# Tail block on the tensor engine: when the last expert pair's output is folded into the PSUM sums

A Trainium2 kernel in raw Bass, reviewed for correctness before it was run.

## The reference

~~~python
import math, functools
import jax, jax.numpy as jnp
from jax import lax
import numpy as np
D_MODEL = 1024
BATCH = 1
SEQ = 512
DEPTH = 1
DEC_BATCH = 8
DEC_SEQ = 4
PAST_LEN = 1024
PAGE_SIZE = 128
EPS = 1e-6
SSD_HEAD_DIM = 64
SSD_INNER = D_MODEL
SSD_HEADS = SSD_INNER // SSD_HEAD_DIM
SSD_GROUPS = 4
SSD_HPG = SSD_HEADS // SSD_GROUPS
SSD_STATE = 128
SSD_CONV = 4
SSD_CHUNK = 128
SSD_CONV_DIM = SSD_INNER + 2 * SSD_GROUPS * SSD_STATE
ATT_HEADS = 8
ATT_HEAD_DIM = 128
ATT_KV_HEADS = 2
ATT_GROUP = ATT_HEADS // ATT_KV_HEADS
IDX_HEADS = 8
IDX_DIM = 64
TOPK_MAX = 256
Q_BLOCK = 128
N_BUCKETS = 32
MAX_DISTANCE = 128
SC_WIDTH = D_MODEL
SC_KERNEL = 3
N_EXPERT_GROUPS = 4
EXPERTS_PER_GROUP = 8
N_EXPERTS = N_EXPERT_GROUPS * EXPERTS_PER_GROUP
EXPERT_FF = 256
TOP_K_EXPERTS = 2
IN_SIZES = (SSD_INNER, SSD_CONV_DIM, SSD_HEADS,
            ATT_HEADS * ATT_HEAD_DIM, ATT_KV_HEADS * ATT_HEAD_DIM, ATT_KV_HEADS * ATT_HEAD_DIM,
            IDX_HEADS * IDX_DIM, IDX_DIM, IDX_HEADS,
            SC_WIDTH, SC_WIDTH, SC_WIDTH,
            3 * D_MODEL)
N_IN = sum(IN_SIZES)
kernel_name = "hybrid_ssd_dsa_shortconv_hmoe_step"
F32 = jnp.float32
def rms_norm(x, w):
    xf = x.astype(F32)
    y = xf * lax.rsqrt(jnp.mean(xf * xf, axis=-1, keepdims=True) + EPS)
    return (y * w.astype(F32)).astype(x.dtype)
def ada_modulation(c, w, b):
    m = jax.nn.silu(c) @ w + b
    return jnp.split(m[:, None, :], 6, axis=-1)
def causal_dwconv(u, prev, w):
    k = w.shape[0]
    n = u.shape[1]
    full = jnp.concatenate([prev.astype(u.dtype), u], axis=1)
    out = sum(full[:, i:i + n] * w[i] for i in range(k))
    return out, full[:, full.shape[1] - (k - 1):]
def t5_bucket(dist):
    n = jnp.maximum(dist, 0)
    max_exact = N_BUCKETS // 2
    large = max_exact + (jnp.log(jnp.maximum(n, 1).astype(F32) / max_exact)
                         / math.log(MAX_DISTANCE / max_exact) * (N_BUCKETS - max_exact)).astype(jnp.int32)
    large = jnp.minimum(large, N_BUCKETS - 1)
    return jnp.where(n < max_exact, n, large)
def ssd_scan(x, dt, a, bm, cm, h0, chunk):
    b, l, g, j, p = x.shape
    n = bm.shape[-1]
    c = l // chunk
    dt = dt.astype(F32)
    adt = (dt * a).reshape(b, c, chunk, g, j)
    xdt = (x.astype(F32) * dt[..., None]).reshape(b, c, chunk, g, j, p)
    bm = bm.astype(F32).reshape(b, c, chunk, g, n)
    cm = cm.astype(F32).reshape(b, c, chunk, g, n)
    cs = jnp.cumsum(adt, axis=2)
    causal = jnp.tril(jnp.ones((chunk, chunk), dtype=bool))
    seg = cs[:, :, :, None] - cs[:, :, None, :]
    decay_ls = jnp.exp(jnp.where(causal[None, None, :, :, None, None], seg, -jnp.inf))
    cb = jnp.einsum('bclgn,bcsgn->bclsg', cm, bm)
    y_diag = jnp.einsum('bclsgj,bcsgjp->bclgjp', cb[..., None] * decay_ls, xdt)
    decay_to_end = jnp.exp(cs[:, :, -1:] - cs)
    chunk_states = jnp.einsum('bcsgn,bcsgj,bcsgjp->bcgjpn', bm, decay_to_end, xdt)
    chunk_decay = jnp.exp(cs[:, :, -1])
    def step(h, inp):
        st, dec = inp
        return h * dec[..., None, None] + st, h
    h_final, h_in = lax.scan(step, h0.astype(F32),
                             (jnp.moveaxis(chunk_states, 1, 0), jnp.moveaxis(chunk_decay, 1, 0)))
    h_in = jnp.moveaxis(h_in, 0, 1)
    y_off = jnp.einsum('bclgn,bcgjpn,bclgj->bclgjp', cm, h_in, jnp.exp(cs))
    return (y_diag + y_off).reshape(b, l, g, j, p), h_final
def ssd_mixer(z, xbc, dt_raw, conv_prev, h0, conv_w, conv_b, dt_bias, a_log, d_skip, norm_w):
    b, l, _ = z.shape
    xbc, conv_new = causal_dwconv(xbc, conv_prev, conv_w)
    xbc = jax.nn.silu(xbc + conv_b)
    xs, bm, cm = jnp.split(xbc, [SSD_INNER, SSD_INNER + SSD_GROUPS * SSD_STATE], axis=-1)
    dt = jax.nn.softplus(dt_raw.astype(F32) + dt_bias.astype(F32))
    a = -jnp.exp(a_log.astype(F32))
    chunk = SSD_CHUNK if l % SSD_CHUNK == 0 else l
    xs5 = xs.reshape(b, l, SSD_GROUPS, SSD_HPG, SSD_HEAD_DIM)
    y, h_final = ssd_scan(xs5, dt.reshape(b, l, SSD_GROUPS, SSD_HPG), a.reshape(SSD_GROUPS, SSD_HPG),
                          bm.reshape(b, l, SSD_GROUPS, SSD_STATE), cm.reshape(b, l, SSD_GROUPS, SSD_STATE),
                          h0.reshape(b, SSD_GROUPS, SSD_HPG, SSD_HEAD_DIM, SSD_STATE), chunk)
    y = y + d_skip.astype(F32).reshape(SSD_GROUPS, SSD_HPG, 1) * xs5.astype(F32)
    gy = (y.reshape(b, l, SSD_INNER) * jax.nn.silu(z.astype(F32))).reshape(b, l, SSD_GROUPS, -1)
    gy = gy * lax.rsqrt(jnp.mean(gy * gy, axis=-1, keepdims=True) + EPS)
    out = (gy.reshape(b, l, SSD_INNER) * norm_w.astype(F32)).astype(z.dtype)
    return out, conv_new, h_final.reshape(b, SSD_HEADS, SSD_HEAD_DIM, SSD_STATE).astype(z.dtype)
def indexer_topk(qi, wi, ki, q_pos, k_pos, topk):
    s = jax.nn.relu(jnp.einsum('bqhd,bld->bqlh', qi, ki).astype(F32) * IDX_DIM ** -0.5)
    score = jnp.einsum('bqlh,bqh->bql', s, wi.astype(F32)) * IDX_HEADS ** -0.5
    score = jnp.where(k_pos[None, None, :] <= q_pos[None, :, None], score, -jnp.inf)
    _, idx = lax.top_k(score, topk)
    return idx
def attend_selected(q, k_sel, v_sel, key_pos, q_pos, rel_bias):
    b, nq = q.shape[:2]
    nsel = k_sel.shape[2]
    qg = q.reshape(b, nq, ATT_KV_HEADS, ATT_GROUP, ATT_HEAD_DIM)
    logits = jnp.einsum('bqhgd,bqnhd->bqhgn', qg, k_sel).astype(F32) * ATT_HEAD_DIM ** -0.5
    dist = q_pos[None, :, None] - key_pos
    bias = rel_bias[t5_bucket(dist)].astype(F32)
    bias = bias.reshape(b, nq, nsel, ATT_KV_HEADS, ATT_GROUP).transpose(0, 1, 3, 4, 2)
    valid = (dist >= 0)[:, :, None, None, :]
    p = jax.nn.softmax(jnp.where(valid, logits + bias, -jnp.inf), axis=-1).astype(v_sel.dtype)
    out = jnp.einsum('bqhgn,bqnhd->bqhgd', p, v_sel)
    return out.reshape(b, nq, ATT_HEADS * ATT_HEAD_DIM)
def dsa_prompt(q, k, v, qi, ki, wi, rel_bias):
    b, s = q.shape[:2]
    topk = min(TOPK_MAX, s // 4)
    nb = s // Q_BLOCK
    k_pos = jnp.arange(s, dtype=jnp.int32)
    take = jax.vmap(lambda arr, ix: arr[ix])
    def blk(args):
        i, qb, qib, wib = args
        q_pos = i * Q_BLOCK + jnp.arange(Q_BLOCK, dtype=jnp.int32)
        idx = indexer_topk(qib, wib, ki, q_pos, k_pos, topk)
        return attend_selected(qb, take(k, idx), take(v, idx), idx, q_pos, rel_bias)
    to_blocks = lambda a: a.reshape(b, nb, Q_BLOCK, *a.shape[2:]).swapaxes(0, 1)
    out = lax.map(blk, (jnp.arange(nb, dtype=jnp.int32), to_blocks(q), to_blocks(qi), to_blocks(wi)))
    return out.swapaxes(0, 1).reshape(b, s, ATT_HEADS * ATT_HEAD_DIM)
def dsa_sample(q, k, v, qi, ki, wi, cache_k, cache_v, cache_kidx, page_table, rel_bias):
    b, n_new = q.shape[:2]
    past = page_table.shape[1] * PAGE_SIZE
    total = past + n_new
    topk = min(TOPK_MAX, total // 4)
    q_pos = past + jnp.arange(n_new, dtype=jnp.int32)
    k_pos = jnp.arange(total, dtype=jnp.int32)
    ki_past = cache_kidx[page_table].reshape(b, past, IDX_DIM).astype(ki.dtype)
    idx = indexer_topk(qi, wi, jnp.concatenate([ki_past, ki], axis=1), q_pos, k_pos, topk)
    in_past = (idx < past)[..., None, None]
    pidx = jnp.minimum(idx, past - 1)
    phys = jax.vmap(lambda pt, ix: pt[ix])(page_table, pidx // PAGE_SIZE)
    off = pidx % PAGE_SIZE
    nidx = jnp.clip(idx - past, 0, n_new - 1)
    take = jax.vmap(lambda arr, ix: arr[ix])
    k_sel = jnp.where(in_past, cache_k[phys, off].astype(k.dtype), take(k, nidx))
    v_sel = jnp.where(in_past, cache_v[phys, off].astype(v.dtype), take(v, nidx))
    return attend_selected(q, k_sel, v_sel, idx, q_pos, rel_bias)
def hier_moe(h, wg, we, w_gate, w_up, w_down):
    b, l, _ = h.shape
    pg = jax.nn.softmax((h @ wg).astype(F32), axis=-1)
    g_sel = jnp.argmax(pg, axis=-1)
    pg_sel = jnp.max(pg, axis=-1)
    fine = (h @ we).astype(F32).reshape(b, l, N_EXPERT_GROUPS, EXPERTS_PER_GROUP)
    gidx = jnp.broadcast_to(g_sel[..., None, None], (b, l, 1, EXPERTS_PER_GROUP))
    pf = jax.nn.softmax(jnp.take_along_axis(fine, gidx, axis=2)[:, :, 0], axis=-1)
    top_p, top_i = lax.top_k(pf, TOP_K_EXPERTS)
    wts = pg_sel[..., None] * top_p / jnp.sum(top_p, axis=-1, keepdims=True)
    expert_id = g_sel[..., None] * EXPERTS_PER_GROUP + top_i
    combine = jnp.sum(jax.nn.one_hot(expert_id, N_EXPERTS, dtype=F32) * wts[..., None], axis=-2).astype(h.dtype)
    gate = jnp.einsum('bld,edf->blef', h, w_gate)
    up = jnp.einsum('bld,edf->blef', h, w_up)
    act = jax.nn.silu(gate) * up * combine[..., None]
    return jnp.einsum('blef,efd->bld', act, w_down)
def parallel_mixer(h, lw, attend, ssm_conv_prev, ssm_h0, sc_conv_prev):
    b, l, _ = h.shape
    split_at = np.cumsum(IN_SIZES)[:-1].tolist()
    (z, xbc, dt_raw, q, k, v, qi, ki, wi, gb, gc, hv, gate_logits) = jnp.split(h @ lw['w_in'], split_at, axis=-1)
    y_a, ssm_conv_new, ssm_h = ssd_mixer(z, xbc, dt_raw, ssm_conv_prev, ssm_h0, lw['ssm_conv_w'], lw['ssm_conv_b'],
                                         lw['ssm_dt_bias'], lw['ssm_a_log'], lw['ssm_d'], lw['ssm_norm_w'])
    k = k.reshape(b, l, ATT_KV_HEADS, ATT_HEAD_DIM)
    v = v.reshape(b, l, ATT_KV_HEADS, ATT_HEAD_DIM)
    y_b = attend(q.reshape(b, l, ATT_HEADS, ATT_HEAD_DIM), k, v, qi.reshape(b, l, IDX_HEADS, IDX_DIM), ki, wi)
    u, sc_conv_new = causal_dwconv(gc * hv, sc_conv_prev, lw['sc_conv_w'])
    y_c = gb * u
    g_a, g_b, g_c = jnp.split(jax.nn.sigmoid(gate_logits), 3, axis=-1)
    merged = g_a * (y_a @ lw['w_out_ssm']) + g_b * (y_b @ lw['w_out_att']) + g_c * (y_c @ lw['w_out_sc'])
    return merged @ lw['w_o'], (k, v, ki, ssm_h, ssm_conv_new, sc_conv_new)
def layer_forward(x, c, lw, attend, ssm_conv_prev, ssm_h0, sc_conv_prev):
    shift1, scale1, gate1, shift2, scale2, gate2 = ada_modulation(c, lw['ada_w'], lw['ada_b'])
    h = rms_norm(x, lw['norm1_w']) * (1 + scale1) + shift1
    mix, new_state = parallel_mixer(h, lw, attend, ssm_conv_prev, ssm_h0, sc_conv_prev)
    x = x + gate1 * mix
    h = rms_norm(x, lw['norm2_w']) * (1 + scale2) + shift2
    x = x + gate2 * hier_moe(h, lw['router_group_w'], lw['router_expert_w'], lw['exp_w_gate'], lw['exp_w_up'], lw['exp_w_down'])
    return x, new_state
def setup_inputs(seed: int = 0) -> dict:
    key = jax.random.key(seed)
    ks = iter(jax.random.split(key, 40))
    nrm = lambda shape, scale: jax.random.normal(next(ks), shape, F32) * scale
    n_pages = PAST_LEN // PAGE_SIZE
    n_pool = (DEC_BATCH * n_pages * 5) // 4
    page_table = jax.random.permutation(next(ks), n_pool)[:DEC_BATCH * n_pages].reshape(DEC_BATCH, n_pages).astype(jnp.int32)
    dt0 = jnp.exp(jax.random.uniform(next(ks), (DEPTH, SSD_HEADS)) * (math.log(0.1) - math.log(1e-3)) + math.log(1e-3))
    return {
        'x_prompt': nrm((BATCH, SEQ, D_MODEL), 1.0),
        'x_sample': nrm((DEC_BATCH, DEC_SEQ, D_MODEL), 1.0),
        'c_prompt': nrm((BATCH, D_MODEL), 1.0),
        'c_sample': nrm((DEC_BATCH, D_MODEL), 1.0),
        'cache_k': nrm((DEPTH, n_pool, PAGE_SIZE, ATT_KV_HEADS, ATT_HEAD_DIM), 1.0),
        'cache_v': nrm((DEPTH, n_pool, PAGE_SIZE, ATT_KV_HEADS, ATT_HEAD_DIM), 1.0),
        'cache_kidx': nrm((DEPTH, n_pool, PAGE_SIZE, IDX_DIM), 1.0),
        'state_ssm': nrm((DEPTH, DEC_BATCH, SSD_HEADS, SSD_HEAD_DIM, SSD_STATE), 0.3),
        'state_ssm_conv': nrm((DEPTH, DEC_BATCH, SSD_CONV - 1, SSD_CONV_DIM), 1.0),
        'state_sc_conv': nrm((DEPTH, DEC_BATCH, SC_KERNEL - 1, SC_WIDTH), 1.0),
        'page_table': page_table,
        'ada_w': nrm((DEPTH, D_MODEL, 6 * D_MODEL), 0.5 * D_MODEL ** -0.5),
        'ada_b': nrm((DEPTH, 6 * D_MODEL), 0.01),
        'norm1_w': 1.0 + nrm((DEPTH, D_MODEL), 0.01),
        'norm2_w': 1.0 + nrm((DEPTH, D_MODEL), 0.01),
        'w_in': nrm((DEPTH, D_MODEL, N_IN), D_MODEL ** -0.5),
        'ssm_conv_w': nrm((DEPTH, SSD_CONV, SSD_CONV_DIM), SSD_CONV ** -0.5),
        'ssm_conv_b': nrm((DEPTH, SSD_CONV_DIM), 0.01),
        'ssm_dt_bias': dt0 + jnp.log(-jnp.expm1(-dt0)),
        'ssm_a_log': jnp.log(jax.random.uniform(next(ks), (DEPTH, SSD_HEADS), minval=1.0, maxval=16.0)),
        'ssm_d': 1.0 + nrm((DEPTH, SSD_HEADS), 0.1),
        'ssm_norm_w': 1.0 + nrm((DEPTH, SSD_INNER), 0.01),
        'sc_conv_w': nrm((DEPTH, SC_KERNEL, SC_WIDTH), SC_KERNEL ** -0.5),
        'rel_bias': nrm((N_BUCKETS, ATT_HEADS), 0.5),
        'w_out_ssm': nrm((DEPTH, SSD_INNER, D_MODEL), SSD_INNER ** -0.5),
        'w_out_att': nrm((DEPTH, ATT_HEADS * ATT_HEAD_DIM, D_MODEL), (ATT_HEADS * ATT_HEAD_DIM) ** -0.5),
        'w_out_sc': nrm((DEPTH, SC_WIDTH, D_MODEL), SC_WIDTH ** -0.5),
        'w_o': nrm((DEPTH, D_MODEL, D_MODEL), D_MODEL ** -0.5),
        'router_group_w': nrm((DEPTH, D_MODEL, N_EXPERT_GROUPS), D_MODEL ** -0.5),
        'router_expert_w': nrm((DEPTH, D_MODEL, N_EXPERTS), D_MODEL ** -0.5),
        'exp_w_gate': nrm((DEPTH, N_EXPERTS, D_MODEL, EXPERT_FF), D_MODEL ** -0.5),
        'exp_w_up': nrm((DEPTH, N_EXPERTS, D_MODEL, EXPERT_FF), D_MODEL ** -0.5),
        'exp_w_down': nrm((DEPTH, N_EXPERTS, EXPERT_FF, D_MODEL), EXPERT_FF ** -0.5),
        'final_norm_w': 1.0 + nrm((D_MODEL,), 0.01),
    }
def reference(x_prompt, x_sample, c_prompt, c_sample, cache_k, cache_v, cache_kidx, state_ssm, state_ssm_conv,
              state_sc_conv, page_table, ada_w, ada_b, norm1_w, norm2_w, w_in, ssm_conv_w, ssm_conv_b, ssm_dt_bias,
              ssm_a_log, ssm_d, ssm_norm_w, sc_conv_w, rel_bias, w_out_ssm, w_out_att, w_out_sc, w_o,
              router_group_w, router_expert_w, exp_w_gate, exp_w_up, exp_w_down, final_norm_w):
    xp, xs = x_prompt, x_sample
    bp = xp.shape[0]
    prompt_rows = [[] for _ in range(6)]
    sample_rows = [[] for _ in range(6)]
    prompt_attn = functools.partial(dsa_prompt, rel_bias=rel_bias)
    for l in range(DEPTH):
        lw = {'ada_w': ada_w[l], 'ada_b': ada_b[l], 'norm1_w': norm1_w[l], 'norm2_w': norm2_w[l], 'w_in': w_in[l],
              'ssm_conv_w': ssm_conv_w[l], 'ssm_conv_b': ssm_conv_b[l], 'ssm_dt_bias': ssm_dt_bias[l],
              'ssm_a_log': ssm_a_log[l], 'ssm_d': ssm_d[l], 'ssm_norm_w': ssm_norm_w[l], 'sc_conv_w': sc_conv_w[l],
              'w_out_ssm': w_out_ssm[l], 'w_out_att': w_out_att[l], 'w_out_sc': w_out_sc[l], 'w_o': w_o[l],
              'router_group_w': router_group_w[l], 'router_expert_w': router_expert_w[l],
              'exp_w_gate': exp_w_gate[l], 'exp_w_up': exp_w_up[l], 'exp_w_down': exp_w_down[l]}
        xp, st_p = layer_forward(
            xp, c_prompt, lw, prompt_attn,
            jnp.zeros((bp, SSD_CONV - 1, SSD_CONV_DIM), xp.dtype),
            jnp.zeros((bp, SSD_HEADS, SSD_HEAD_DIM, SSD_STATE), xp.dtype),
            jnp.zeros((bp, SC_KERNEL - 1, SC_WIDTH), xp.dtype))
        sample_attn = functools.partial(dsa_sample, cache_k=cache_k[l], cache_v=cache_v[l], cache_kidx=cache_kidx[l],
                                        page_table=page_table, rel_bias=rel_bias)
        xs, st_s = layer_forward(xs, c_sample, lw, sample_attn, state_ssm_conv[l], state_ssm[l], state_sc_conv[l])
        for i in range(6):
            prompt_rows[i].append(st_p[i])
            sample_rows[i].append(st_s[i])
    y_prompt = rms_norm(xp, final_norm_w)
    y_sample = rms_norm(xs, final_norm_w)
    k_p, v_p, kidx_p, ssm_p, ssm_conv_p, sc_conv_p = [jnp.stack(r) for r in prompt_rows]
    k_s, v_s, kidx_s, ssm_s, ssm_conv_s, sc_conv_s = [jnp.stack(r) for r in sample_rows]
    return (y_prompt, y_sample, k_p, v_p, kidx_p, ssm_p, ssm_conv_p, sc_conv_p,
            k_s, v_s, kidx_s, ssm_s, ssm_conv_s, sc_conv_s)
_drawn_inputs = setup_inputs
def setup_inputs(seed=0):
    import zlib
    import numpy as np
    out = dict(_drawn_inputs(seed))
    spreads = {}
    factors = {'cache_k': 8.15,
     'cache_kidx': 3.376,
     'norm1_w': 4.181,
     'norm2_w': 7.771,
     'ssm_conv_b': 11.56,
     'ssm_d': 5.34,
     'ssm_norm_w': 21.919,
     'rel_bias': 3.667,
     'final_norm_w': 175.109}
    for name, (base, spread) in spreads.items():
        noise = np.random.default_rng([zlib.crc32(name.encode()), seed]).standard_normal(out[name].shape)
        drawn = base * np.exp(spread * noise) if base else spread * noise
        out[name] = __import__('jax').numpy.asarray(drawn.astype(out[name].dtype))
    for name, factor in factors.items():
        out[name] = (out[name] * factor).astype(out[name].dtype)
    return out
~~~

## The kernel before

This version passed the check below.

Parts that the change does not touch are left out, as marked.

~~~python
from collections import defaultdict
from contextlib import ExitStack
import numpy as np
import concourse.bass as bass
from concourse import mybir
F32 = mybir.dt.float32
I32 = mybir.dt.int32
U32 = mybir.dt.uint32
ACT = mybir.ActivationFunctionType
ALU = mybir.AluOpType
AX = mybir.AxisListType.X
P = 128
D = 1024
DC = D // P
SEQ = 512
QT = SEQ // P
NB, NS = 8, 4
NEW = NB * NS
NT = SEQ + NEW
HALF = NT // 2
NSEQ = 1 + NB
PAGE = 128
PAGES = 8
PAST = PAGE * PAGES
POOL = 80
KEYS = PAST + NEW
H_ATT, DH, KV = 8, 128, 2
GRP = H_ATT // KV
H_IDX, D_IDX = 8, 64
TOPK_P, TOPK_S = min(256, SEQ // 4), min(256, (PAST + NS) // 4)
H_SSD, P_SSD, N_SSD, G_SSD = 16, 64, 128, 4
HPG = H_SSD // G_SSD
XBC = 16
K_SSD, K_SC = 4, 3
SEG_P, SEG_S = K_SSD - 1 + SEQ, K_SSD - 1 + NS
W_XB = SEG_P + NB * SEG_S
SSEG_P, SSEG_S = K_SC - 1 + SEQ, K_SC - 1 + NS
W_SC = SSEG_P + NB * SSEG_S
NE, FF = 32, 256
NG, EPG = 4, 8
NP = NE // 2
CAP = 64
ROUNDS = -(-(SEQ + NB * NS) // CAP)
NO_ROW = 4 * NT
EPS = 1e-6
NEG_ADD = -1e30
NOT_KEY = -1e38
CHOSEN = -3e38
REL = 384
REL_TOP = 255
RING = 8
T_ADA = 0
T_KI = 16
T_QI = T_KI + 1
T_K = T_QI + 4
T_V = T_K + 2
T_Q = T_V + 2
T_Z = T_Q + 8
T_SHORT = T_Z + 48 + 32
T_MERGE = T_SHORT + 16
T_O = T_MERGE + 32
T_END = T_O + 8
# ... lines 63 to 66 left out
O_Z, O_XBC, O_DT, O_Q, O_K, O_V, O_QI, O_KI, O_WI, O_GB, O_GC, O_HV, O_GATE = (
# ... lines 68 to 106 left out
CONST_AT = {}
# ... lines 108 to 111 left out
CONST_W = _at
PARAM_AT = {}
# ... lines 114 to 120 left out
PARAM_W = _at
# ... lines 122 to 140 left out
def build(nc, ins, outs):
    ctx = ExitStack()
    with ctx:
        in_use = []
        def sem(name):
            in_use.append(nc.alloc_semaphore(name=name))
# ... lines 147 to 155 left out
        A = Arena(ctx.enter_context(nc.sbuf_tensor("arena", [P, size], F32)), size)
# ... lines 157 to 201 left out
        psum = ctx.enter_context(nc.psum_tensor("psum", [P, 8, 512], F32))
        pair = [psum[:, 2 * i:2 * i + 2, 0:HALF] for i in range(4)]
        QUARTERS = tuple((NEW * j, NEW) for j in range(4))
        QUARTER = NT // 4
# ... lines 206 to 221 left out
        rel_dram = nc.dram_tensor("rel_dram", [H_ATT, P, REL + 1], F32).ap()
        short_dram = nc.dram_tensor("short_dram", [8, P, NT], F32).ap()
# ... lines 224 to 319 left out
        cs_dram = nc.dram_tensor("cs_dram", [P, P], F32).ap()
        y_rows = nc.dram_tensor("y_rows", [2 * NT, D], F32).ap()
# ... lines 322 to 345 left out
        TWO = [(T_QI, qiT[:, 0:2, :]), (T_QI + 2, qiT[:, 2:4, :]), (T_K, kT)] + [
# ... lines 347 to 353 left out
        page_tab = ctx.enter_context(nc.sbuf_tensor("page_tab", [1, NB * PAGES], I32))
# ... lines 355 to 360 left out
        IDX_UNITS = [(qt, h) for qt in range(1, QT) for h in range(H_IDX)]
        IDX_AT = [6 * (j // 2) + 4 * (j % 2) for j in range(9)]
        s_kiout = sem("index_keys_out")
        s_smps, s_smout, s_kidup = sem("small_turned"), sem("small_out"), sem("index_keys_twice")
        KC = [(0, 512), (512, 512), (1024, NEW)]
        ROWS_BANK, TURN_BANK = (6, 7, 4, 5), (6, 6, 7, 4)
        with nc.Block() as block:
# ... lines 368 to 708 left out
            LX = W_XB - 3
            LS = W_SC - 2
# ... lines 711 to 726 left out
            FIRST_OUTS = outs_written[0]
# ... lines 728 to 731 left out
            A_UNITS = [(qt, h) for qt in range(QT) for h in range(H_ATT)]
            NU = len(A_UNITS)
            N_MAIN = 48
            A0 = 6
            N_SEVEN = 24
            XB_FIRST = 12
            Z_FIRST = 20
            XB_ROWS = [*range(4, 16), *range(4)]
# ... lines 740 to 748 left out
            CONVS = {34: 1, 36: 1, 38: 1, 39: 1, 40: 1, 41: 2, 42: 1, 43: 2, 44: 1, 45: 2, 46: 1, 47: 2}
# ... lines 750 to 1056 left out
            def _(dve):
# ... lines 1058 to 1174 left out
                PROMPT_ROUNDS = (3, 3, 2, 2, 2, 2, 2)
                NEW_ROUNDS = (3, 2, 2, 3, 2, 2, 3, 3, 3, 3, 2, 2, 2)
                N_NEW = len(PROMPT_ROUNDS) + len(NEW_ROUNDS)
# ... lines 1178 to 1224 left out
            LAST_OUTS = outs_written[0]
# ... lines 1226 to 1479 left out
        EARLY = 6
        early_x, early_b = A.at(a_x, 8, NT), A.at(a_xb + 12 * W_XB, 2 * EARLY - 8, NT)
        early = [early_x[:, i, :] for i in range(8)] + [early_b[:, i, :] for i in range(2 * EARLY - 8)]
        N_HALF = 4 * EARLY
# ... lines 1484 to 1493 left out
        C_UNITS = [(i, g) for i in range(QT) for g in range(G_SSD)]
        NCU = len(C_UNITS)
# ... lines 1496 to 1514 left out
        MADE_XDT, MADE_ARGS, MADE_DECAYED, MADE_MIX, MADE_Y = range(1, 6)
        NEW_TURNED, NEW_DECAYS, NEW_CARRIED, NEW_CB, NEW_OFF, NEW_Y = range(1, 7)
# ... lines 1517 to 1524 left out
        SPREAD = NB * (NEW + NS)
# ... lines 1526 to 1549 left out
        LATE = 8 - EARLY
        N_SEVEN = 8
        SWAPPED = (1, 0)
        T_SEVEN = T_MERGE + 16
# ... lines 1554 to 1583 left out
        with nc.Block() as block:
# ... lines 1585 to 2208 left out
            XG = 4
# ... lines 2210 to 2212 left out
            BLOCKS, SLOTS, LEAD = 3 * NP, 8, 4
# ... lines 2214 to 2220 left out
            W_BLK = 4 * D
# ... lines 2222 to 2260 left out
            NR = 5
            W_LG = NE + 8
# ... lines 2263 to 2297 left out
            h2_rows = nc.dram_tensor("h2_rows", [NT, D], F32).ap()
# ... lines 2299 to 2716 left out
                        if p == NP - 1:
                            down(r, p - 1)
                        gate_up(r, p)
                        if p + 1 < NP:
                            turn_x(r, p + 1)
                        if 0 < p < NP - 1:
                            down(r, p - 1)
                        turn_act(r, p)
                        if p == 4:
                            pe.wait_ge(s_oh, r * 4 + 2)
                            turn_slots(r, range(4))
                        if p == 5:
                            pe.wait_ge(s_oh, r * 4 + 3)
                            turn_slots(r, (4,))
                        if p == 9:
                            pe.wait_ge(s_oh, r * 4 + 4)
                            slots(r + 2, 0)
                            slots(r + 2, 1)
                    down(r, NP - 1)
                    pe.wait_ge(s_yo, r * NP + (NP + 1))
            @block.scalar
            def _(act):
                with act.Fori(0, rounds(act)) as r:
                    for p in range(NP):
                        k = p % 2
                        act.wait_ge(s_gu, r * NP + (p + 1 + LEAD))
                        act.activation(sil[:, k, :], psum[:, 2 + k, 0:FF], ACT.Silu).then_inc(s_silu12, 1)
                        act.wait_ge(s_aps, r * NP + (p + 1))
                        act.activation(actT[:, k, :], psum[:, 6, 0:2 * P], ACT.Copy).then_inc(s_asb, 1)
            @block.vector
            def _(dve):
                def mix(r, p):
                    k = p % 2
                    dve.wait_ge(s_silu12, r * NP + (p + 1))
                    dve.tensor_tensor(actb[:, k, :], sil[:, k, :], psum[:, 2 + k, FF:2 * FF],
                                      ALU.mult).then_inc(s_act, 1)
                def y_out(r, p):
                    k = p % 2
                    dve.wait_ge(s_dn, r * NP + (p + 1 + LEAD))
                    if k:
                        dve.wait_ge(scat[1], r * (8 * NP) + (p // 2 + 1) * 16)
                    elif p:
                        dve.wait_ge(scat[0], r * (8 * NP) + p // 2 * 16)
                    if p == 1:
                        dve.tensor_copy(tab_last, tab_i[:, NP - 1:NP])
                    dve.tensor_scalar(yst[:, k, :].rearrange("p (a n) -> p a n", n=512), psum[:, 4:6, :],
                                      wtab[:, p:p + 1], None, ALU.mult).then_inc(s_yo, 1)
                def one_hot_slots():
                    dve.tensor_tensor(slot_of, const("iota").unsqueeze(1).to_broadcast([P, 2 * NR, CAP]),
                                      rank.unsqueeze(2).to_broadcast([P, 2 * NR, CAP]),
                                      ALU.is_equal).then_inc(s_onehot, 1)
                def x_out(r, p):
                    dve.wait_ge(s_xps, r * NP + (p + XG + 1))
                    dve.tensor_tensor(xgT[:, p % 2, :].rearrange("p (c n) -> p c n", n=P),
                                      psum[:, 0:2, :].rearrange("p a (c n) -> p (a c) n", n=P),
                                      mods[:, 24:32, 0:1].to_broadcast([P, DC, P]), ALU.add).then_inc(s_xsb, 1)
                def last_slots(r):
                    tiles = [(i, P if i < 4 else NEW, e) for i in range(NR) for e in range(2)]
                    for i, m, e in tiles:
                        last = dve.tensor_scalar(tok_slot[i][0:m, CAP * e:CAP * e + CAP], slot_of[0:m, i, :],
                                                 of_last[0:m, i, e:e + 1], None, ALU.mult)
                    last.then_inc(s_oh, 1)
                    dve.wait_ge(s_oh, r * 4 + 1)
                    for i, m, e in tiles:
                        at = tok_slot[i][0:m, CAP * e:CAP * e + CAP]
                        last = dve.scalar_tensor_tensor(at, slot_of[0:m, NR + i, :], of_last[0:m, NR + i, e:e + 1], at,
                                                        ALU.mult, ALU.add)
                    last.then_inc(s_oh, 1)
                def places(n):
                    dve.wait_ge(s_tabps, n)
                    dve.tensor_scalar(tabf, psum[:, 7, 0:NP], float(NO_ROW), None, ALU.add).then_inc(s_tabf, 1)
                    dve.wait_ge(s_tabf, n)
                    dve.tensor_copy(tab_i, tabf).then_inc(s_tabi, 1)
                    dve.wait_ge(s_tabi, n)
                    dve.tensor_scalar(gat_i, tab_i, 1, None, ALU.logical_shift_right).then_inc(s_idx, 1)
                def weights(n):
                    dve.wait_ge(s_tabw, n)
                    dve.tensor_copy(wtab, psum[:, 7, NP:2 * NP]).then_inc(s_wtab, 1)
                    dve.wait_ge(s_wtab, n)
                link = link_of(dve, v_link12)
                bc = lambda a, *s: a.to_broadcast([P, *s])
                dve.wait_ge(s_hs11, 2)
                one_hot_slots()
                dve.wait_ge(s_rank, 2)
                link(dve.tensor_reduce(mx[:, 0:1], psum[:, 2, 0:NE], AX, ALU.max))
                link(dve.scalar_tensor_tensor(mx[:, 1:ROUNDS], const("iota")[:, 1:ROUNDS], float(CAP),
                                              bc(mx[:, 0:1], ROUNDS - 1), ALU.mult, ALU.is_lt))
                link(dve.tensor_reduce(mx[:, 0:1], mx[:, 1:ROUNDS], AX, ALU.add))
                link(dve.tensor_scalar(mx[:, 0:1], mx[:, 0:1], 1.0, None, ALU.add))
                dve.tensor_copy(rounds_i, mx[:, 0:1]).then_inc(s_slot, 1)
                dve.tensor_tensor(gexp, lg[:, :, NE:NE + NG], bc(g8[:, :, 0:1], NR, NG),
                                  ALU.subtract).then_inc(s_gi, 1)
                dve.tensor_tensor(p2, e8[:, :, 1], e8[:, :, 0], ALU.subtract).then_inc(s_pe2o, 1)
                places(1)
                dve.wait_ge(s_ge, 1)
                link(dve.tensor_reduce(gsum, gexp, AX, ALU.add))
                dve.wait_ge(s_pe2, 1)
                link(dve.scalar_tensor_tensor(mx[:, 0:NR], p2, 1.0, gsum, ALU.add, ALU.mult))
                link(dve.reciprocal(wcol[:, 0, :], mx[:, 0:NR]))
                link(dve.tensor_tensor(wcol[:, 1, :], wcol[:, 0, :], p2, ALU.mult))
                for k in range(2):
                    last = dve.tensor_tensor(pick[:, 1, NR * k:NR * k + NR], full[k],
                                             bc(wcol[:, k, :].unsqueeze(2), NR, NE), ALU.mult)
                last.then_inc(s_pickw, 1)
                weights(1)
                dve.memset(tok_slot[4], 0.0)
                link(dve.memset(tab_last_f, float(NO_ROW)))
                dve.tensor_scalar(of_last, pick[:, 0, :, NE - 2:NE], 0.0, None, ALU.is_lt)
                link(dve.tensor_copy(tab_last, tab_last_f))
                dve.sem_inc(s_act, 2)
                dve.sem_inc(s_yo, 1)
                dve.sem_inc(s_xsb, 1)
                with dve.Fori(0, rounds(dve)) as r:
                    x_out(r, 0)
                    for p in range(NP):
                        if p == NP - 1:
                            y_out(r, p - 1)
                        mix(r, p)
                        if p + 1 < NP:
                            x_out(r, p + 1)
                        if 0 < p < NP - 1:
                            y_out(r, p - 1)
                        if p == 3:
                            last_slots(r)
                        if p == 5:
                            dve.wait_ge(s_ohp, r * 2 + 1)
                            dve.tensor_copy(slot_tok[:, 0:SEQ], psum[:, 7, :]).then_inc(s_oh, 1)
                        if p == 6:
                            dve.wait_ge(s_ohp, r * 2 + 2)
                            dve.tensor_copy(slot_tok[:, SEQ:NT], psum[:, 7, 0:NEW]).then_inc(s_oh, 1)
                        if p == 8:
                            dve.tensor_scalar(rank, rank, float(-CAP), None, ALU.add).then_inc(s_rankdown, 1)
                            dve.wait_ge(s_rankdown, r + 1)
                            one_hot_slots()
                    y_out(r, NP - 1)
                    dve.wait_ge(s_round, r + 2)
                    places(r + 2)
                    weights(r + 2)
            s_yc, s_pe13, s_yres, s_sq13, s_std13, s_y13, s_r13 = (sem(n) for n in (
                "y_rows_added", "tail_products_done", "y_residual", "squares3", "std3", "y_ready", "rstd3_ready"))
            PE13_SUMS, PE13_SPREAD = (9, 11), (10, 12)
            v_link13 = v_link6
            s_yrs = [sem(f"y_rows_loaded{i}") for i in range(NR)]
            yr = A.at(a_q, NR, 2 * D)
            sq13 = A.at(a_w, DC, NT)
            rq13 = A.at(a_w + DC * NT, QUARTER)
            tmp13 = A.at(a_w + DC * NT + QUARTER, DC, NEW)
            LOADED = (0, 4, 1, 2, 3)
            TURNED = (0, 1, 2, 4, 3)
            PART = ((0, 64, 0), (256, 72, 64))
            SUMS = (1, 4)
            SUMMED = (2, 3)
            def part_quarters(ap, h):
                lo, n, _ = PART[h]
                return ap[:, lo:lo + 4 * n].rearrange("p (q n) -> p q n", q=4)
            def turned(c, i):
                if i == 4:
                    return psum[:, 0, c * NEW:c * NEW + NEW]
                at = c % 2 * 256 + i % 2 * P
                return psum[:, 4 * (i // 2) + c // 2, at:at + P]
            @block.sync
            def _(sp):
                sp.wait_ge(s_scattered, 1)
                for i in LOADED:
                    m = P if i < 4 else NEW
                    sp.dma_start(yr[0:m, i, :], y_rows[2 * i * P:2 * i * P + 2 * m, :].rearrange(
                        "(p w) n -> p (w n)", w=2)).then_inc(s_yrs[i], 16)
                for h in range(2):
                    lo, hi = PART[h][0], PART[h][0] + 4 * PART[h][1]
                    for c in range(0, DC, 2):
                        sp.wait_ge(s_y13, DC * h + c + 2)
                        write(sp, outs["y"][:, c:c + 2, lo:hi], sq13[:, c:c + 2, lo:hi])
                sp.wait_ge(s_out, outs_written[0])
            @block.tensor
            def _(pe):
                def part_sums(h, c):
                    lo, n, at = PART[h]
                    pe.wait_ge(s_sq13, DC * h + c + 1)
                    if c == 0:
                        pe.wait_ge(s_yres, DC + 1 + 2 if h else 4)
                    for q in range(4):
                        mm = pe.matmul(psum[32 * q:32 * q + 32, SUMS[h], 0:n], lhsT=const("ones")[:, 0:32],
                                       rhs=sq13[:, c, lo + q * n:lo + q * n + n], start=(c == 0), stop=(c == DC - 1))
                    if c == DC - 1:
                        mm.then_inc(s_pe13, 1)
                def part_spread(h):
                    _, n, at = PART[h]
                    pe.wait_ge(s_r13, h + 1)
                    for q in range(4):
                        mm = pe.matmul(psum[:, 4 * h + q, 0:n],
                                       lhsT=const("ident")[32 * q:32 * q + 32, 32 * q:32 * q + 1].to_broadcast([32, P]),
                                       rhs=rq13[32 * q:32 * q + 32, at:at + n], start=True, stop=True)
                    mm.then_inc(s_pe13, 1)
                def last_pair(half):
                    for c in range(DC):
                        out, rhs = ((psum[:, 0, c * NEW:c * NEW + NEW], slot_tok[:, SEQ:NT]) if half == 2 else
                                    (psum[:, 4 * half + c // 2, c % 2 * 256:c % 2 * 256 + 256],
                                     slot_tok[:, 256 * half:256 * half + 256]))
                        pe.matmul(out, lhsT=yst[:, 1, c * P:c * P + P], rhs=rhs,
                                  start=(c == 0 if half == 2 else c % 2 == 0), stop=False, skip_group_check=True)
                for i in TURNED:
                    m = P if i < 4 else NEW
                    if i == 0:
                        last_pair(0)
                    if i in SUMMED:
                        pe.wait_ge(s_yrs[i], 16)
                    else:
                        pe.wait_ge(s_yc, {0: 1, 4: 2, 1: 3}[i])
                    if i == 2:
                        last_pair(1)
                    if i == 4:
                        pe.wait_ge(s_yres, 2)
                        last_pair(2)
                    for c in range(DC):
                        if i in SUMMED:
                            pe.matmul(turned(c, i), lhsT=yr[0:m, i, D + c * P:D + c * P + P],
                                      rhs=const("ident", m)[:, 0:m], start=False, stop=False, skip_group_check=True)
                        mm = pe.matmul(turned(c, i), lhsT=yr[0:m, i, c * P:c * P + P], rhs=const("ident", m)[:, 0:m],
                                       start=False, stop=True, skip_group_check=True)
                        if i == 3 and c % 2:
                            mm.then_inc(s_pe13, 1)
                    if i != 3:
                        mm.then_inc(s_pe13, 1)
                for c in range(DC):
                    part_sums(0, c)
                for c in range(DC):
                    if c == 4:
                        part_spread(0)
                    part_sums(1, c)
                part_spread(1)
            @block.scalar
            def _(act):
                def root(h):
                    _, n, at = PART[h]
                    act.wait_ge(s_pe13, PE13_SUMS[h])
                    act.activation(rq13[:, at:at + n], psum[:, SUMS[h], 0:n], ACT.Sqrt, bias=eps_col[:, 0:1],
                                   scale=1.0 / D).then_inc(s_std13, 1)
                act.wait_ge(s_scattered, 1)
                act.activation(rq13[:, 0:1], eps_col[:, 0:1], ACT.Sqrt)
                for c in range(DC):
                    act.wait_ge(s_yres, c + 1)
                    act.activation(sq13[:, c, 0:256], xT[:, c, 0:256], ACT.Square).then_inc(s_sq13, 1)
                for c in range(DC):
                    if c == 2:
                        root(0)
                    act.wait_ge(s_yres, DC + 1 + c + 1)
                    act.activation(sq13[:, c, 256:NT], xT[:, c, 256:NT], ACT.Square).then_inc(s_sq13, 1)
                root(1)
            @block.vector
            def _(dve):
                link = link_of(dve, v_link13)
                def rows_added(i):
                    m = P if i < 4 else NEW
                    dve.wait_ge(s_yrs[i], 16)
                    a, b = yr[0:m, i, 0:D], yr[0:m, i, D:2 * D]
                    dve.tensor_tensor(a, a, b, ALU.add).then_inc(s_yc, 1)
                def residual(half, a, b):
                    for c in range(a, b):
                        dve.wait_ge(s_pe13, 2 if half == 0 else 5 + c // 2)
                        dst = xT[:, c, 256 * half:256 * half + 256]
                        src = psum[:, 4 * half + c // 2, c % 2 * 256:c % 2 * 256 + 256]
                        dve.scalar_tensor_tensor(dst, src, mods[:, 40 + c, 0:1], dst, ALU.mult,
                                                 ALU.add).then_inc(s_yres, 1)
                def inverse(h):
                    _, n, at = PART[h]
                    dve.wait_ge(s_std13, h + 1)
                    dve.reciprocal(rq13[:, at:at + n], rq13[:, at:at + n]).then_inc(s_r13, 1)
                def final(h, a, b):
                    _, n, at = PART[h]
                    dve.wait_ge(s_pe13, PE13_SPREAD[h])
                    for c in range(a, b):
                        dve.scalar_tensor_tensor(part_quarters(sq13[:, c, :], h), part_quarters(xT[:, c, :], h),
                                                 param("final")[:, c:c + 1], psum[:, 4 * h:4 * h + 4, 0:n],
                                                 ALU.mult, ALU.mult).then_inc(s_y13, 1)
                for i in LOADED[0:3]:
                    rows_added(i)
                residual(0, 0, DC)
                dve.wait_ge(s_pe13, 4)
                by_token = lambda a: a.rearrange("p c (b t) -> p c b t", t=NS)
                link(dve.tensor_tensor(
                    by_token(tmp13), psum[:, 0, 0:DC * NEW].rearrange("p (c b t) -> p c b t", b=NB, t=NS),
                    mods[:, 40:48, 1:NSEQ].unsqueeze(3).to_broadcast([P, DC, NB, NS]), ALU.mult))
                dve.tensor_tensor(xT[:, :, SEQ:NT], xT[:, :, SEQ:NT], tmp13, ALU.add).then_inc(s_yres, 1)
                residual(1, 0, 5)
                inverse(0)
                residual(1, 5, DC)
                final(0, 0, 5)
                inverse(1)
                final(0, 5, DC)
                final(1, 0, DC)
def inputs_of(x_prompt, x_sample, c_prompt, c_sample, cache_k, cache_v, cache_kidx, state_ssm, state_ssm_conv,
              state_sc_conv, page_table, ada_w, ada_b, norm1_w, norm2_w, w_in, ssm_conv_w, ssm_conv_b,
              ssm_dt_bias, ssm_a_log, ssm_d, ssm_norm_w, sc_conv_w, rel_bias, w_out_ssm, w_out_att, w_out_sc,
              w_o, router_group_w, router_expert_w, exp_w_gate, exp_w_up, exp_w_down, final_norm_w):
    f = lambda a: np.asarray(a)
    def cols(v):
        v = f(v)
        return v.reshape(-1, P).T
    def tiles(w):
        w = f(w)
        return w.reshape(DC, P, -1, P).transpose(2, 1, 0, 3).reshape(-1, P, DC * P)
    wi = f(w_in)[0]
    def cut(at, n):
        return tiles(wi[:, at:at + n])
    narrow = np.concatenate([wi[:, O_KI:O_KI + D_IDX], wi[:, O_DT:O_DT + H_SSD], wi[:, O_WI:O_WI + H_IDX],
                             np.zeros((D, P - D_IDX - 24), wi.dtype)], 1)
    c_, h_, b_ = cut(O_GC, D), cut(O_HV, D), cut(O_GB, D)
    gates = [cut(O_GATE + i * D, D) for i in range(3)]
    projections = [tiles(f(w)[0]) for w in (w_out_ssm, w_out_att, w_out_sc)]
    ada = f(ada_w)[0].reshape(4, 2, P, 12, 512).transpose(3, 0, 2, 1, 4).reshape(48, P, DC * P)
    xbc, z = cut(O_XBC, 2048), cut(O_Z, D)
    main = np.concatenate([np.stack([c_, h_, b_], 1).reshape(24, P, D), xbc[4:], xbc[:4], z[2:], z[:2]], 0)
    main = np.concatenate([main.reshape(8, 6, P, D), ada[T_KI:].reshape(8, 4, P, D)], 1).reshape(80, P, D)
    stream = [ada[:T_KI], tiles(narrow), cut(O_QI, 512),
              cut(O_K, 256), cut(O_V, 256), cut(O_Q, D), main,
              np.stack([projections[2], gates[2]], 1).reshape(16, P, D),
              np.stack([projections[1], gates[1]], 1).reshape(16, P, D),
              np.concatenate([gates[0].reshape(4, 2, P, D), projections[0].reshape(4, 2, P, D)], 1).reshape(16, P, D),
              tiles(f(w_o)[0])]
    weights = np.concatenate(stream, 0)
    assert weights.shape[0] == T_END
    def feat(a):
        return f(a).reshape(-1, DC, P).transpose(2, 1, 0)
    x = np.concatenate([f(x_prompt).reshape(SEQ, D), f(x_sample).reshape(NEW, D)], 0)
    c = np.concatenate([f(c_prompt), f(c_sample)], 0)
    router = np.concatenate([f(router_expert_w)[0], f(router_group_w)[0]], 1)
    rel = np.zeros((P, H_ATT), np.float32)
    rel[:32] = f(rel_bias)
    part = {
        "ada_b": cols(f(ada_b)[0]), "norm1": cols(f(norm1_w)[0]), "norm2": cols(f(norm2_w)[0]),
        "final": cols(final_norm_w),
        "conv_w": f(ssm_conv_w)[0].reshape(K_SSD, XBC, P).transpose(2, 1, 0).reshape(P, -1),
        "conv_b": cols(f(ssm_conv_b)[0]),
        "sc_w": f(sc_conv_w)[0].reshape(K_SC, 8, P).transpose(2, 1, 0).reshape(P, -1),
        "dt_bias": np.broadcast_to(f(ssm_dt_bias), (P, H_SSD)), "a_log": np.broadcast_to(f(ssm_a_log), (P, H_SSD)),
        "d_skip": cols(np.repeat(f(ssm_d)[0], P_SSD)), "ssm_norm": cols(f(ssm_norm_w)[0]), "rel_bias": rel,
        "c": feat(c).reshape(P, -1), "router": router.reshape(DC, P, 36).transpose(1, 0, 2).reshape(P, -1),
        "conv_prev": f(state_ssm_conv)[0].reshape(NB, 3, XBC, P).transpose(3, 2, 0, 1).reshape(P, -1),
        "sc_prev": f(state_sc_conv)[0].reshape(NB, 2, 8, P).transpose(3, 2, 0, 1).reshape(P, -1),
    }
    params = np.concatenate([part[n] for n in PARAM_AT], 1)
    assert params.shape == (P, PARAM_W)
    ck, cv, ci = f(cache_k)[0], f(cache_v)[0], f(cache_kidx)[0]
    pages_k = ck.transpose(0, 3, 2, 1).reshape(POOL, P, KV * PAGE)
    pages_v = cv.reshape(POOL, PAGE, KV * DH)
    pages_i = ci.transpose(0, 2, 1)
    state = f(state_ssm)[0].transpose(3, 0, 1, 2).reshape(N_SSD, NB * D)
    w_gu = np.stack([f(exp_w_gate)[0], f(exp_w_up)[0]], 1)
    w_gu = w_gu.reshape(NE, 2, 2, DC // 2, P, FF).transpose(0, 4, 2, 1, 3, 5).reshape(NE, P, 2 * DC * FF)
    w_down = f(exp_w_down)[0].reshape(NE, 2, P, D).transpose(0, 2, 1, 3).reshape(NE, P, 2 * D)
    arrays = {"weights": weights, "params": params, "consts": np.concatenate(list(shape_constants().values()), 1),
              "x": feat(x), "pages_k": pages_k, "pages_v": pages_v, "pages_i": pages_i, "state": state,
              "page_table": f(page_table).reshape(1, -1), "w_gu": w_gu, "w_down": w_down}
    return {k: np.ascontiguousarray(v) for k, v in arrays.items()}
OUTS = {"y": (P, DC, NT), "k": (P, 2, NT), "v": (P, 5, 256), "ki": (D_IDX, NT), "ssm_p": (N_SSD, D),
        "conv": (P, XBC, 27), "sc_conv": (P, 8, 18), "ssm_s": (N_SSD, NB * D)}
def launch(nc, arrays):
    ins = {k: nc.dram_tensor(f"in_{k}", a.shape, mybir.dt.from_np(a.dtype), kind="ExternalInput").ap()
           for k, a in arrays.items()}
    outs = {k: nc.dram_tensor(f"out_{k}", s, F32, kind="ExternalOutput").ap() for k, s in OUTS.items()}
    build(nc, ins, outs)
def kernel(**inputs):
    import concourse.bacc as _bacc
    from concourse.bass_utils import run_bass_kernel_spmd as _run
    arrays = inputs_of(**inputs)
    nc = _bacc.Bacc("TRN2", target_bir_lowering=False, num_devices=1)
    launch(nc, arrays)
    r = _run(nc, [{f"in_{k}": a for k, a in arrays.items()}], core_ids=[0]).results[0]
    o = {k: r[f"out_{k}"] for k in OUTS}
    y = o["y"].transpose(2, 1, 0).reshape(NT, D)
    k = o["k"].transpose(2, 1, 0)
    ki = o["ki"].T
    v = o["v"].transpose(1, 0, 2).reshape(5 * P, KV, DH)
    ssm_p = o["ssm_p"].reshape(N_SSD, H_SSD, P_SSD).transpose(1, 2, 0)
    ssm_s = o["ssm_s"].reshape(N_SSD, NB, H_SSD, P_SSD).transpose(1, 2, 3, 0)
    conv = o["conv"].transpose(2, 1, 0).reshape(27, XBC * P)
    sc = o["sc_conv"].transpose(2, 1, 0).reshape(18, D)
    c = np.ascontiguousarray
    return (c(y[:SEQ].reshape(1, SEQ, D)), c(y[SEQ:].reshape(NB, NS, D)),
            c(k[:SEQ].reshape(1, 1, SEQ, KV, DH)), c(v[:SEQ].reshape(1, 1, SEQ, KV, DH)),
            c(ki[:SEQ].reshape(1, 1, SEQ, D_IDX)), c(ssm_p[None, None]), c(conv[:3][None, None]),
            c(sc[:2][None, None]), c(k[SEQ:].reshape(1, NB, NS, KV, DH)),
            c(v[SEQ:SEQ + NEW].reshape(1, NB, NS, KV, DH)), c(ki[SEQ:].reshape(1, NB, NS, D_IDX)),
            c(ssm_s[None]), c(conv[3:].reshape(1, NB, 3, XBC * P)), c(sc[2:].reshape(1, NB, 2, D)))
~~~

## The change

After the expert rounds, the last pair's result never goes through DRAM. It is multiplied straight from `yst[:, 1]` by `slot_tok` into the PSUM banks that then accumulate the transposed `y_rows`. The change issues `last_pair(0)` and `last_pair(1)` back to back, ahead of the loop over `TURNED`. The tensor engine then does both prompt halves while the `y_rows` loads and the row additions are still under way, leaving the transposes and `last_pair(2)` after the waits.

~~~diff
--- before.py
+++ after.py
@@ -2913,18 +2913,16 @@
                                     (psum[:, 4 * half + c // 2, c % 2 * 256:c % 2 * 256 + 256],
                                      slot_tok[:, 256 * half:256 * half + 256]))
                         pe.matmul(out, lhsT=yst[:, 1, c * P:c * P + P], rhs=rhs,
                                   start=(c == 0 if half == 2 else c % 2 == 0), stop=False, skip_group_check=True)
+                last_pair(0)
+                last_pair(1)
                 for i in TURNED:
                     m = P if i < 4 else NEW
-                    if i == 0:
-                        last_pair(0)
                     if i in SUMMED:
                         pe.wait_ge(s_yrs[i], 16)
                     else:
                         pe.wait_ge(s_yc, {0: 1, 4: 2, 1: 3}[i])
-                    if i == 2:
-                        last_pair(1)
                     if i == 4:
                         pe.wait_ge(s_yres, 2)
                         last_pair(2)
                     for c in range(DC):
~~~

## The check

The check is the build for the chip, then a run in the instruction-level simulator with its race detector on. The run must end, and the outputs must be finite and agree with the reference within bounds. The ways it can end:

A. it passes
B. a data race: two accesses to the same memory (SBUF, PSUM or DRAM) that nothing orders, a PSUM bank conflict among them
C. a semaphore race: a wait that different increments can meet, or an increment or clear that is not ordered with a wait and can change what the wait sees
D. deadlock or hang: instructions wait on each other for ever, whether the build finds the cycle, the simulator stops, or the run times out
E. NaN or inf turns up in an output or on the way
F. wrong values: finite, but they differ from the reference by more than the check allows
G. a read of memory that was never written or still holds another tile's data, or an access out of bounds
H. the build refuses the kernel: no space, an operand or instruction that the hardware rules do not allow, or a check of the builder such as low-precision accumulation
I. the chip stops the program with an error

## The review, before the run

**What moves.** `last_pair(0)` already ran before any tail wait: `i == 0` comes first in `TURNED` and the call preceded `wait_ge(s_yc, 1)`. Its position is effectively unchanged. `last_pair(1)` used to run after the waits `s_yc >= 1`, `s_yc >= 3` and `s_yrs[2] >= 16`. Now it runs after none of them. Its only guard is the last line of the round loop, `pe.wait_ge(s_yo, r * NP + (NP + 1))`. No new `nc.Block()` appears between the rounds and the tail, so no block boundary adds a barrier.

**Operands of the moved matmuls.**
- `yst[:, 1]` is written by `y_out(r, 15)`. `s_yo` starts at 1 and gains 16 per round, so the wait for `16r + 17` is met exactly by that write. Safe.
- `slot_tok[:, 256:512]` comes from the copy at `p == 5`. PE waits for `s_oh >= 4r + 4` at `p == 9`, which covers it. Safe.

**Destinations of `last_pair(1)`.** These are `psum[:, 4 + c // 2, ...]`, banks 4 to 7, each filled in two halves of 256 columns.
- Banks 4 and 5 were read by `y_out` through `psum[:, 4:6, :]`. That read finishes before the `s_yo` increment. Safe.
- Bank 6 was read by the ACT copy into `actT`, which increments `s_asb`. The `down` body is not shown, but the final `down` consumes that `actT`, so it must follow. Safe.
- Bank 7 is the doubtful one. At `p == 9` PE issues `slots(r + 2, 0)` and `slots(r + 2, 1)`, whose results DVE reads only at the end of the round. The DVE order is `y_out(r, NP - 1)` (raises `s_yo`), `wait_ge(s_round, r + 2)`, `places(r + 2)`, `weights(r + 2)`. `places` reads `psum[:, 7, 0:NP]`, columns 0 to 15. `weights` reads `psum[:, 7, NP:2 * NP]`, columns 16 to 31. Both run unconditionally, also in the final round.

With `c = 6`, `last_pair(1)` writes `psum[:, 7, 0:256]` with `start=True`, the same columns. The `s_yo` increment that releases PE precedes both reads in DVE order, so it says nothing about them. No later increment by DVE is awaited by PE before these writes.

In the old order, `s_yc >= 1` came from `rows_added`, which DVE reaches only after `weights` and its `wait_ge(s_wtab, n)`. That wait ordered bank 7, and the move drops it. Inside the loop, the next round's `turn_slots` is covered by `s_oh`; the tail has no counterpart.

The Trainium skill's PSUM page also says that a TensorE write and a VectorE read on the same bank and quadrant collide. The seven-odd matmuls before `c = 6` in each half only make a delay likely; they are not an order. DVE may in addition be held on `s_round`.

**Values.** The table read in the last round is for a round that does not follow, so a corrupted `tabf` or `wtab` need not reach `y`. An output comparison might therefore look fine; the race detector is what objects.

**Other suspicions, closed.**
- Accumulation flags: each bank of 4 to 7 gets `start=True` on even `c`. The odd half finds clear bits and overwrites. Tiles 0 and 1 touch only banks 0 to 3, so the later accumulation of tiles 2 and 3 is intact.
- Bank 0 for the new tokens: `last_pair(2)` still follows `s_yres >= 2`, when both halves of bank 0 have been read.
- Semaphores: the moved calls neither wait nor increment. The `s_pe13` counts (1, 2, 3, 4, then 5 to 8) are unchanged, so no new cycle or ambiguous wait.
- Shapes, dtypes and indices are unchanged.

**Least trusted place:** the `c = 6` write to bank 7 against `places(r + 2)` and `weights(r + 2)` of the final round.

A 8%, B 86%, C 1%, D 1%, E 1%, F 1%, G 1%, H 0.5%, I 0.5%

Forecast: B

## The result

The version failed with a data race.

~~~text
PsumBankConflict: PSUM bank conflict (core 0): PE WRITE(psum) and the earlier DVE READ(psum) both use PSUM bank 7, partitions 0-31, and nothing orders them: the earlier instruction is DVE instruction #1332 and engine PE is only synchronized with DVE instructions through #1328. Two engines may not access one 2048-byte PSUM bank within the same 32-partition quadrant at the same time, reads included and whether or not their bytes overlap (here partitions 0-127 on DVE and 0-127 on PE): the bank is one single-ported RAM per partition and the hardware does not arbitrate. On trn2 the NEFF runs to completion and NRT reports TRAINIUM_NC_ERROR_TYPE_PSUM_COLLISION (NRT_EXEC_COMPLETED_WITH_ERR, code 1004), a colliding read can return corrupted data and a colliding Activation or DVE write is mostly dropped; measured for every pairing of a PE write, an Activation read or write and a DVE read or write in one block, clean across quadrants and across banks. Order the two with a semaphore wait, or put them on different banks. (neuron-cc's scheduler fences such pairs, in a pass concourse does not run; Tile serializes the accesses to each PSUM bank.)
Prior Instruction I-12393 : DVE TensorCopy wait:S[weights_in_psum]>=R[DVE_tmp_12383] out=[dt.float32@arena_set+52726:[[53120, 128], [1, 16]]] in=[dt.float32@psum_set+3600:[[4096, 128], [1, 16]]]  update:S[weights_out]++1
Current Instruction I-12438 :  PE Matmult out=[dt.float32@psum_set+3584:[[4096, 128], [1, 256]]] in=[dt.float32@arena_set+800:[[53120, 128], [1, 256]], dt.float32@arena_set+34838:[[53120, 128], [1, 128]]] start_tensor_calc=True stop_tensor_calc=False tile_size=(128, 128) tile_position=(0, 0) 
~~~

## The repair

A later version passed the same check. Against the failing version:

~~~diff
--- before.py
+++ after.py
@@ -2909,21 +2909,22 @@
                     mm.then_inc(s_pe13, 1)
                 def last_pair(half):
                     for c in range(DC):
                         out, rhs = ((psum[:, 0, c * NEW:c * NEW + NEW], slot_tok[:, SEQ:NT]) if half == 2 else
                                     (psum[:, 4 * half + c // 2, c % 2 * 256:c % 2 * 256 + 256],
                                      slot_tok[:, 256 * half:256 * half + 256]))
                         pe.matmul(out, lhsT=yst[:, 1, c * P:c * P + P], rhs=rhs,
                                   start=(c == 0 if half == 2 else c % 2 == 0), stop=False, skip_group_check=True)
                 last_pair(0)
-                last_pair(1)
                 for i in TURNED:
                     m = P if i < 4 else NEW
+                    if i == 1:
+                        last_pair(1)
                     if i in SUMMED:
                         pe.wait_ge(s_yrs[i], 16)
                     else:
                         pe.wait_ge(s_yc, {0: 1, 4: 2, 1: 3}[i])
                     if i == 4:
                         pe.wait_ge(s_yres, 2)
                         last_pair(2)
                     for c in range(DC):
                         if i in SUMMED:
~~~

## Why

**The fault.** The hoisted line `last_pair(1)` runs straight after the expert rounds. The last thing PE waits for before it is the loop's closing line, `pe.wait_ge(s_yo, r * NP + (NP + 1))`. DVE raises `s_yo` inside `y_out(r, NP - 1)`. After that, DVE still runs these lines in the same trip:

- `dve.wait_ge(s_round, r + 2)`
- `places(r + 2)`, which reads `psum[:, 7, 0:NP]`
- `weights(r + 2)`, which reads `psum[:, 7, NP:2 * NP]`

`NP` is 16, so the two reads cover columns 0 to 15 and 16 to 31 of bank 7. `last_pair(1)` writes `psum[:, 4 * half + c // 2, ...]`. At `c = 6` that is bank 7, columns 0 to 255, with `start=True`. Nothing orders this write after the reads.

**The tool's message.** A bank holds 512 fp32 elements, so `psum_set+3584` is bank 7, column 0, and `+3600` is bank 7, column 16.

- The 256-wide matmul with `start_tensor_calc=True` is therefore `last_pair(1)` at `c = 6`. `last_pair(0)` stays in banks 0 to 3.
- The 16-wide TensorCopy that waits on `weights_in_psum` and updates `weights_out` is the copy into `wtab`. Its wait value is a register, so it is the call inside the loop and not `weights(1)`.
- Copies of earlier rounds precede the last `y_out` in DVE order, so the conflicting copy belongs to the final round.

The instruction numbers fit. If `y_out`'s `tensor_scalar` is #1328, then `places` supplies #1329 to #1331 (`tabf`, `tab_i`, `gat_i`) and the copy into `wtab` is #1332. PE is synchronised exactly through #1328. This mapping is inferred from code order and assumes waits are not numbered separately.

**Why the old order passed.** `last_pair(1)` stood at `i == 2`, after PE had waited for `s_yc >= 1` and `s_yc >= 3`. DVE reaches `rows_added`, which raises `s_yc`, only after `dve.wait_ge(s_wtab, n)` in `weights`. The wait for row additions thus also protected bank 7, though its semaphore is named for the row additions.

**The repair.** It deletes the hoisted `last_pair(1)` and adds `if i == 1: last_pair(1)` at the top of the loop. `TURNED` is `(0, 1, 2, 4, 3)`, so tile 0 has already passed `pe.wait_ge(s_yc, 1)`. That first increment comes from `rows_added(0)`, which follows these DVE waits in program order:

- `s_wtab` closes the `weights` read.
- `s_tabf` closes the `places` read.

Both bank 7 reads have finished before the write, so this is a real cure. It also still runs one tile earlier than the original, before PE waits for `s_yc >= 3`.

The hoisted `last_pair(0)` stays and is unrelated to the fault. It came before any tail wait in the original as well, and it writes banks 0 to 3.

**Not settled.** The report names only the `wtab` read. The `tabf` read is unordered with the write for the same reason, and the message does not say why it was not the one reported. Nor does the message say that the accesses overlapped in time; it says that nothing orders them. Whether the outputs would have agreed with the reference was not run.

## On a chip

It can do harm on a chip: the Trainium skill's PSUM page says a TensorE write and a VectorE read in one bank and quadrant at the same time raise `PSUM_COLLISION`, the run ends with status 1004, and the read may return wrong data. Whether the two meet depends on timing, which nothing shown measures. The printed tail uses neither `wtab` nor the index tables made from `tabf`, so wrong values in `y` are not established, but an error status would be possible all the same.

## The review in hindsight

The review was right, in both letter and place. The deciding step was to ask what DVE still does after the increment that releases PE: "The `s_yo` increment that releases PE precedes both reads in DVE order, so it says nothing about them." It then traced what the old position had relied on: "That wait ordered bank 7, and the move drops it." It also kept the race apart from the output values, since the tables read last serve a round that does not follow.

One detail is wrong. "The seven-odd matmuls before `c = 6` in each half" miscounts: six matmuls precede `c = 6` in a half, and the wording can be read as if both halves led to bank 7. `last_pair(0)` never touches that bank, so fourteen matmuls of the two calls precede the write: eight from half 0 and six from half 1. This does not affect the conclusion, because a run of matmuls on PE is no order against DVE.

## What to carry to other kernels

When work is moved ahead of a wait, list everything that wait ordered, not only the data it is named for. Here a semaphore for row additions also proved that an older PSUM read had finished. For each PSUM bank the moved instruction writes, find the last read or write of it by every other engine and check that the remaining wait can be met only once that access has completed; an increment that merely comes later in that engine's program order may not show this. Check by bank and quadrant, including the leftover reads of a loop's final trip.
